# A change to a kernel

A Trainium2 kernel in raw Bass. Each change is traced through the code before it is run; then its result is given, and at the end why.

## The inputs

From the reference program:

~~~python
D_MODEL = 1024
BATCH = 1
SEQ = 512
DEPTH = 1
DEC_BATCH = 8
DEC_SEQ = 1
PAST_LEN = 2048
PAGE_SIZE = 128
D_MIX = 2 * D_MODEL
D_ATTN = D_MIX // 2
D_SSM = D_MIX - D_ATTN
MLA_HEADS = 8
QK_NOPE = 128
QK_ROPE = 64
V_HEAD = D_ATTN // MLA_HEADS
Q_RANK = 384
KV_RANK = 256
ROPE_THETA = 10000.0
SOFTMAX_SCALE = (QK_NOPE + QK_ROPE) ** -0.5
SSD_HEADDIM = 64
SSD_HEADS = D_SSM // SSD_HEADDIM
SSD_GROUPS = 2
HEADS_PER_GROUP = SSD_HEADS // SSD_GROUPS
D_STATE = 128
CONV_W = 4
CONV_DIM = D_SSM + 2 * SSD_GROUPS * D_STATE
CHUNK = 128
Q_BLOCK = 128
EPS = 1e-6
NEG_BIG = -1e30
SPLIT_POINTS = (Q_RANK,
                Q_RANK + KV_RANK,
                Q_RANK + KV_RANK + QK_ROPE,
                Q_RANK + KV_RANK + QK_ROPE + D_ATTN,
                Q_RANK + KV_RANK + QK_ROPE + D_ATTN + D_SSM,
                Q_RANK + KV_RANK + QK_ROPE + D_ATTN + D_SSM + CONV_DIM)
D_IN_PROJ = SPLIT_POINTS[-1] + SSD_HEADS
kernel_name = 'hymba_mla_ssd_decode_step'
~~~

The reference program's inputs, by name, type and shape:

~~~text
x_prompt: float32 [1, 512, 1024]
x_sample: float32 [8, 1, 1024]
cache_ckv: float32 [1, 160, 128, 256]
cache_krope: float32 [1, 160, 128, 64]
state_conv: float32 [1, 8, 3, 1536]
state_ssm: float32 [1, 8, 16, 64, 128]
page_table: int32 [8, 16]
norm_pre: float32 [1, 1024]
w_in: float32 [1, 1024, 4304]
q_a_norm: float32 [1, 384]
w_q_b: float32 [1, 384, 1536]
kv_a_norm: float32 [1, 256]
w_uk: float32 [1, 256, 8, 128]
w_uv: float32 [1, 256, 8, 128]
conv_w: float32 [1, 4, 1536]
conv_b: float32 [1, 1536]
dt_bias: float32 [1, 16]
a_log: float32 [1, 16]
d_skip: float32 [1, 16]
ssm_norm: float32 [1, 1024]
w_out: float32 [1, 2048, 1024]
norm_post: float32 [1, 1024]
~~~

## The kernel

This version passes the check below. Parts that the changes do not touch are left out, as marked.

~~~python
import concourse.bass as bass
from concourse import mybir
from contextlib import ExitStack
F = mybir.dt.float32
R = mybir.dt.float32r
I32 = mybir.dt.int32
ALU = mybir.AluOpType
ACT = mybir.ActivationFunctionType
AX = mybir.AxisListType
P = 128
D = 1024
NT, NB = 512, 8
TT = NT + NB
HALF = TT // 2
KD = D // P
H, NOPE, ROPE, VH = 8, 128, 64, 128
QR, KVR = 384, 256
SH, HD, GR, NS = 16, 64, 2, 128
CH, NCH = 128, 4
XT = 12
PAST, PAGE = 2048, 128
NPAGE = PAST // PAGE
PHYS = 160
SCALE = (NOPE + ROPE) ** -0.5
EPS = 1e-6
NEG = -1e30
# ... lines 27 to 33 stand in the diff
    UNIT0.append(_u)
    _u += {"in": 2, "qb": 4, "out": _it[3] if _it[0] == "out" else 0}[_it[0]]
UNIT0.append(_u)
NIN_UNITS = UNIT0[NIN]
NSTEP = 2 * NPAGE
SLOT = [divmod(16 * 19 + 3 + 32 * n // 3, 16) for n in range(NSTEP)]
VSLOT = [divmod(min(16 * 19 + 32 * (n + 1) // 3 + 10, 16 * NIN - 1), 16) for n in range(NSTEP - 1)]
C_PRE, C_QA, C_KV, C_CW, C_CB, C_D, C_SN, C_PN = 0, 8, 11, 13, 61, 73, 81, 89
NCOL = 97
M_ID, M_ONE, M_TRI, M_MQ, M_ML = range(5)
T_E0, T_E1, T_RQ, T_RK = range(4)
NORM_TILES = [8, 3, 2, 4, 4, 16]
NORM_WIDTH = [D, QR, KVR, 512, 512, D]
SQ0 = [sum(NORM_TILES[:i]) for i in range(7)]
SUMS = [3, 2, 1, 0, 0, 12]
SUM0 = [sum(SUMS[:i]) for i in range(7)]
INV0 = [0, 2, 4, 6, 6, 6]
SHARE = 5
LAST = ((0, 4), (4, 7), (7, 8))
NOUT = 16
# ... lines 54 to 68 stand in the diff
for _i, _it in enumerate(ITEMS[:NIN]):
    if _it[0] == "in" and TILES[_it[1]][0] in "zx":
        (ZT if TILES[_it[1]][0] == "z" else XI)[TILES[_it[1]][1]] = _i
TB = TT * 4
A_, B_, C_, D_, K_ = 0, 16 * TB, 32 * TB, 44 * TB, 56 * TB
F_ = K_ + 4 * TB
G_ = F_ + 24576
H_ = G_ + 36864
def build(nc, a):
    ctx = ExitStack()
    BASE = (nc.sbuf_base + 63) // 64 * 64
    def at(name, shape, dt, off):
        return nc.alloc_sbuf_tensor_at(name, shape, dt, offset=BASE + off).ap()
    def sem(name):
        return ctx.enter_context(nc.semaphore(name))
# ... lines 84 to 103 left out
    w_ukT = at("w_ukT", [P, H, KVR], F, B_ + 12 * TB)
# ... lines 105 to 115 left out
    outp = at("outp", [P, 8, TT], F, D_ + 8 * TB)
# ... lines 117 to 124 left out
    v = at("v", [P, NCH, H * VH], F, F_)
# ... lines 126 to 142 left out
    sq = [at("sq0", [P, TT], F, H_ + 3 * TB), at("sq1", [P, TT], F, H_ + 4 * TB)]
# ... lines 144 to 182 left out
    def col(c):
        return cols[:, c:c + 1]
    pm = ctx.enter_context(nc.psum_tensor("pm", [P, 4, 512], F))
# ... lines 186 to 207 left out
    a_xhi, a_whi, a_sq, a_rt = sem("xw_hi_done"), sem("w_hi_done"), sem("squares_done"), sem("roots_done")
# ... lines 209 to 226 left out
    p_acc, p_half, p_ss, p_aux = sem("acc_full"), sem("out_first_half_used"), sem("square_totals"), sem("aux_full")
    p_sc, p_tr, p_pv, p_pn = sem("page_scored"), sem("prob_transposed"), sem("o_lat_transposed"), sem("page_values_done")
    v_upd = sem("o_lat_updated")
    v_scaled, g_scaled, g_fin = sem("out_scaled"), sem("last_out_scaled"), sem("last_out_done")
    p_tot, g_xe, v_gs, v_sn = sem("group_total"), sem("x_to_end_done"), sem("sample_gated"), sem("sample_normed")
    g_sqg, g_gm = sem("group_squares_added"), sem("ssm_normed")
    p_x, p_b, p_cb, p_st, p_y = sem("xs_transposed"), sem("b_transposed"), sem("cb_full"), sem("state_full"), sem("y_full")
    p_bct, p_v, p_os, p_ring = sem("bc_transposed"), sem("v_full"), sem("o_sample_full"), sem("ring_full")
    p_s, p_o = sem("s_full"), sem("o_full")
    s_cols, s_rot, s_rows = sem("cols_loaded"), sem("rotations_loaded"), sem("rows_loaded")
    halves = [slice(0, HALF), slice(HALF, TT)]
    def slot(i):
        return i % 2 if i < NIN else (i - NIN + 2) % 4
    def loaded(i):
# ... lines 241 to 246 stand in the diff
        return [ITEM_QUADS[i]] if i in ITEM_QUADS else []
    def bank(use):
        return 1 + RING_AT[use] % 2
    def steps(i, r=None):
        return [n for n, (item, k) in enumerate(SLOT) if item == i and r in (None, k // 8)]
    def sums(i, r):
        return [n for n, (item, k) in enumerate(VSLOT) if item == i and k // 8 == r]
    def poff(qb):
        return P * qb * (qb + 1) // 2
    def toff(kb):
        return 512 * kb - P * kb * (kb - 1) // 2
    block = ctx.enter_context(nc.Block())
    @block.sync
    def _(sp):
        def load_item(i):
            it, s = ITEMS[i], slot(i)
            if i >= NIN + 4:
                sp.wait_ge(v_wlo, i - 3)
            elif i >= NIN + 2:
                sp.wait_ge(p_o, 4 * H)
            elif i >= NIN:
                sp.wait_ge(p_y, 8)
            elif i >= 2:
                sp.wait_ge(v_wlo, i - 1)
            if it[0] == "in":
                sp.dma_start(w_raw[s], a["w_in"][it[1]]).then_inc(s_wl[s], 16)
            elif it[0] == "qb":
                sp.dma_start(w_raw[s][:, 0:768], a["w_qb"][it[1]]).then_inc(s_wl[s], 16)
            else:
                sp.dma_start(w_raw[s], a["w_out"][it[2], it[4]]).then_inc(s_wl[s], 16)
# ... lines 277 to 333 left out
        def load_bcs(b):
            if b >= 2:
                sp.wait_ge(v_dot, 8 * (b - 1))
                sp.wait_ge(v_h, 8 * (b - 1))
            sp.dma_start(bcs[b % 2], bc_dram.rearrange("(k b) n -> b k n", b=NB)[b].partition_broadcast(P))\
              .then_inc(s_bcs[b % 2], 16)
# ... lines 340 to 354 left out
        sp.wait_ge(p_acc, NIN_UNITS)
        sp.wait_ge(v_ev, NIN_UNITS)
# ... lines 357 to 380 left out
        load_bcs(0)
        load_bcs(1)
# ... lines 383 to 396 left out
        load_bcs(2)
        store_state(0)
        store_state(1)
        sp.wait_ge(s_hs0, 32)
        sp.wait_ge(v_dot, 16)
        load_item(NIN)
        load_item(NIN + 1)
        load_bcs(3)
        sp.wait_ge(s_out, 48)
        load_bcs(4)
        load_bcs(5)
        load_item(NIN + 2)
        load_item(NIN + 3)
# ... lines 410 to 417 stand in the diff
            load_item(i)
            if i >= NIN + 20:
                store_state(i - NIN - 18)
        def store_out(h, m):
            if m < SHARE:
                sp.wait_ge(v_fin, SHARE * h + m + 1)
            else:
                sp.wait_ge(g_fin, (8 - SHARE) * h + m - SHARE + 1)
            sp.dma_start(a["o_y"][:, m, halves[h]], outp[:, m, halves[h]]).then_inc(s_out, 16)
        for i in range(NIN + 26, len(ITEMS)):
            load_item(i)
        for m in (0, 1, 5, 2, 3, 6, 4, 7):
            store_out(0, m)
        for n, (m0, m1) in enumerate(LAST):
            sp.wait_ge(v_fin, SHARE + n + 1)
            sp.dma_start(a["o_y"][:, m0:m1, halves[1]], outp[:, m0:m1, halves[1]]).then_inc(s_out, 16)
        sp.wait_ge(s_ssm, 16)
        sp.wait_ge(s_cv, 16)
        sp.wait_ge(s_hst, 16 * (NB - 2))
        sp.wait_ge(s_out, 16 * 14)
    @block.scalar
    def _(act):
        def hi(i):
# ... lines 441 to 449 stand in the diff
                act.wait_ge(p_y, 8)
            elif i >= 2:
                act.wait_ge(p_acc, UNIT0[i - 1])
            act.activation(w_hi[s][:, 0:n], w_raw[s][:, 0:n], ACT.Copy).then_inc(a_whi, 1)
        def square(inst, j, src):
            n, width = SQ0[inst] + j, NT if inst in (3, 4) else TT
            if inst == 0:
                act.activation((sqa, sqb)[j // 4][:, j % 4, :], src, ACT.Square).then_inc(a_sq, 1)
                return
            if inst in (3, 4):
                t = n - SQ0[3]
                act.wait_ge(p_st, 2 * NCH)
                if t >= 2:
                    act.wait_ge(g_sqg, (1, 1, 2, 3, 4, 4)[t - 2])
            else:
                need = SUM0[inst] + (max(j - 2, 1) if j >= 2 else 0)
                if need:
                    act.wait_ge(g_sq, need)
            act.activation(sq[n % 2][:, 0:width], src, ACT.Square).then_inc(a_sq, 1)
        def out_square(j):
            h, m = j // 8, j % 8
            if j == 0:
                act.wait_ge(g_sqg, 6)
            if m >= 2:
# ... lines 474 to 480 stand in the diff
        def root(inst, dst):
            for h in range(2):
                act.wait_ge(p_ss, (2 * inst if inst < 5 else 6) + h + 1)
                act.activation(dst[:, halves[h]], px[:, h, 0:HALF], ACT.Sqrt, bias=epsc, scale=1.0 / NORM_WIDTH[inst])\
                   .then_inc(a_rt, 1)
        def group_log(g):
            n = RING_AT["sum", g]
            act.wait_ge(p_ring, n + 1)
            act.activation((r_pre, sqs)[g][:, 0:NT], pm[:, bank(("sum", g)), :], ACT.Ln, bias=epsc, scale=1.0 / 512)\
               .then_inc(a_ring, 1)
        def group_factor(g):
            x = (r_pre, sqs)[g][:, 0:NT]
            act.wait_ge(a_ring, RING_AT["sum", g] + 1)
            act.activation(x, x, ACT.Exp, scale=-0.5).then_inc(a_inv, 1)
        def tap(t):
            act.wait_ge(v_ev, UNIT0[XI[t]] + 2)
            if t >= 2:
                act.wait_ge(a_silu, t - 1)
            act.activation(u[t % 2][:, 0:NT], xbc[:, t, 0:NT], ACT.Copy, scale=col(C_CW + 4 * t + 3)).then_inc(a_tap, 1)
        def silu_x(t):
            act.wait_ge(v_conv, t + 1)
            act.wait_ge(g_last, t + 1)
            act.activation(xbc[:, t, 0:NT], u[t % 2][:, 0:NT], ACT.Silu, bias=col(C_CB + t)).then_inc(a_silu, 1)
        def silu_z(t):
            act.wait_ge(v_ev, UNIT0[ZT[t]] + 2)
# ... lines 506 to 523 left out
        def x_high(k):
            act.wait_ge(s_x[k // 2], 16)
            act.activation(xw_hi[:, k, :], xraw[:, k, :], ACT.Copy, scale=col(C_PRE + k)).then_inc(a_xhi, 1)
# ... lines 527 to 543 left out
        for i in range(NIN):
# ... lines 545 to 548 left out
            if i + 2 < NIN:
                hi(i + 2)
# ... lines 551 to 561 left out
            if i == 6:
                root(2, r_kv)
                for k in range(3):
                    act.wait_ge(v_qa, k + 1)
                    act.activation(qn_hi[:, k, :], first[:, k, :], ACT.Copy, scale=col(C_QA + k)).then_inc(a_qhi, 1)
# ... lines 567 to 615 left out
        def copy_v(n):
            act.wait_ge(p_v, n + 1)
            act.activation(v[:, n % 4, 512 * (n // 4):512 * (n // 4) + 512], pm[:, 2 + n % 2, :], ACT.Copy).then_inc(a_v, 1)
        def copy_k(h):
# ... lines 620 to 622 left out
            act.activation(kn[:, h % 2, :], pm[:, bank(("k", h)), :], ACT.Copy).then_inc(a_ring, 1)
        def exps(h, b):
            n_ = 4 * h + b
            act.wait_ge(v_m, n_ + 1)
            if h >= 2:
                act.wait_ge(p_ring, RING_AT["t", h - 2, 3] + 1)
            i0, n, k = poff(b), P * (b + 1), 4 * (h % 2) + b
            act.activation(pr[:, h % 2, i0:i0 + n], px[:, n_ % 3, 0:n], ACT.Exp, bias=nmx[:, k:k + 1], accum_out=rsum[:, k:k + 1])\
               .then_inc(a_p, 1)
        def copy_pt(h, b):
            act.wait_ge(p_ring, RING_AT["t", h, b] + 1)
            if h:
                act.wait_ge(p_o, 4 * h + b - 3)
            act.activation(pt[:, toff(b):toff(b) + 512 - P * b], pm[:, bank(("t", h, b)), 0:512 - P * b], ACT.Copy)\
               .then_inc(a_ring, 1)
# ... lines 638 to 640 left out
        def ssm_high(t):
            act.wait_ge(g_gm, t + 1)
            act.activation(mix_hi[:, 8 + t, 0:NT], xbc[:, t, 0:NT], ACT.Copy, scale=col(C_SN + t)).then_inc(a_shi, 1)
# ... lines 644 to 650 left out
        for t in range(12, 16):
            silu_z(t)
        for n in range(8):
            copy_v(n)
            if 2 <= n <= 6:
                decays(n - 2)
        act.wait_ge(p_bct, 1)
        act.activation(u[1][0:32, 0:P], px[0:32, 3, 0:P], ACT.Copy).then_inc(a_bct, 1)
        exp_ea(0)
        exp_ea(1)
        act.wait_ge(s_dx, 64)
        act.activation(dxs[:, 1], dxs[:, 1], ACT.Exp).then_inc(a_dx, 1)
        copy_k(0)
# ... lines 664 to 676 stand in the diff
                decays(5)
                continue
            if s:
                mix_high(s - 1)
            if 1 <= s <= 3:
                exp_ea(2 * s)
                decays(4 * s + 2)
            if s + 2 < H:
# ... lines 685 to 692 stand in the diff
            if 1 <= s <= 4:
                gated_square(2 * s - 1)
            if 1 <= s <= 3:
                exp_ea(2 * s + 1)
# ... lines 697 to 709 stand in the diff
            if i + 3 < len(ITEMS):
                hi(i + 3)
# ... lines 712 to 725 stand in the diff
    def _(dve):
        order = [0]
        def link(ins):
            order[0] += 1
            ins.then_inc(v_order, 1)
            dve.wait_ge(v_order, order[0])
        def lo(i):
            s, n = slot(i), 768 if ITEMS[i][0] == "qb" else 1024
            dve.wait_ge(a_whi, i + 3)
            dve.tensor_tensor(w_lo[s][:, 0:n], w_raw[s][:, 0:n], w_hi[s][:, 0:n].bitcast(F), ALU.subtract)\
               .then_inc(v_wlo, 1)
        def evac(i):
            it = ITEMS[i]
            for r in range(UNIT0[i + 1] - UNIT0[i]):
# ... lines 740 to 744 left out
                n, h = UNIT0[i] + r, r % 2
                dve.wait_ge(p_acc, n + 1)
                src = pm[:, n % 4, 0:HALF]
                if it[0] == "in":
                    kind, k = TILES[it[1]]
                    dst = {"qa": lambda: first[:, k, :], "c": lambda: first[:, 3 + k, :], "kd": lambda: first[:, 5, :],
                           "z": lambda: z[:, k, :], "x": lambda: xbc[:, k, :]}[kind]()
                    if i < 3:
                        dve.tensor_copy(dst[:, halves[h]], src).then_inc(v_ev, 1)
                    else:
                        dve.tensor_tensor(dst[:, halves[h]], src, r_pre[:, halves[h]], ALU.mult).then_inc(v_ev, 1)
                else:
                    dve.tensor_scalar(q[:, 2 * it[1] + r // 2, halves[h]], src, SCALE, None, ALU.mult).then_inc(v_ev, 1)
        def inverse(inst, r, parts=(0, 1)):
            for h in parts:
                x = r[:, halves[h]]
# ... lines 761 to 763 left out
        def rope_k():
            for h in range(2):
                dve.wait_ge(p_aux, X_KR)
                dve.wait_ge(s_rot, 64)
                for src, tab, dst in ((px[:, h, 0:HALF], cosT, sq[0]), (px[:, 2 + h, 0:HALF], sinT, sq[1])):
                    last = dve.tensor_tensor(dst[:, halves[h]], src, tab[:, halves[h]], ALU.mult)
# ... lines 770 to 773 left out
            link(dve.tensor_tensor(krz[0][0:64, :], sq[0][0:64, :], sq[1][0:64, :], ALU.add))
            link(dve.tensor_tensor(krz[1][64:128, :], sq[0][64:128, :], sq[1][64:128, :], ALU.add))
        def rope_q(r):
            dve.wait_ge(p_aux, X_RQ + r)
            for h in range(2):
                last = dve.tensor_tensor(sq[0][:, halves[h]], px[:, 2 * (r % 2) + h, 0:HALF], sinT[:, halves[h]], ALU.mult)
# ... lines 780 to 784 left out
            dve.tensor_tensor(q[:, 8 + r, :], q[:, 8 + r, :], sq[0], ALU.add).then_inc(v_rq, 1)
            dve.wait_ge(v_rq, r + 1)
        def conv(t):
            dve.wait_ge(a_tap, t + 1)
            b = u[t % 2]
            for s in range(1, 4):
                last = dve.scalar_tensor_tensor(b[:, s:NT], xbc[:, t, 0:NT - s], col(C_CW + 4 * t + 3 - s), b[:, s:NT],
# ... lines 792 to 831 left out
        def x_low(k):
            dve.wait_ge(a_xhi, k + 1)
            dve.scalar_tensor_tensor(xw_lo[:, k, :], xraw[:, k, :], col(C_PRE + k), xw_hi[:, k, :].bitcast(F),
# ... lines 835 to 851 left out
        for j in range(1, 4):
            dve.wait_ge(a_sq, 4 + j + 1)
# ... lines 854 to 857 left out
        for i in range(NIN):
            evac(i)
            if i + 2 < NIN:
                lo(i + 2)
# ... lines 862 to 871 left out
            if i == 7:
                for k in range(3):
                    dve.wait_ge(a_qhi, k + 1)
                    dve.wait_ge(v_qa, k + 1)
                    dve.scalar_tensor_tensor(qn_lo[:, k, :], first[:, k, :], col(C_QA + k), qn_hi[:, k, :].bitcast(F),
                                             ALU.mult, ALU.subtract).then_inc(v_qlo, 1)
                inverse(2, r_kv)
                for k in range(2):
                    dve.scalar_tensor_tensor(ckv[:, k, :], first[:, 3 + k, :], col(C_KV + k), r_kv,
# ... lines 881 to 933 left out
            if i == 17:
                dve.wait_ge(p_aux, X_QL)
                dve.wait_ge(g_init, 7)
                for r in range(2):
                    link(dve.tensor_copy(qlp[:, r, :, 0:H].rearrange("p b h -> p h b"),
                                         px[:, 0, 64 * r:64 * r + 64].rearrange("p (h b) -> p h b", h=H)))
                dup = px[:, 1, 0:64].rearrange("p (h b) -> p h b", h=H)
                link(dve.tensor_copy(qrl[0:64, :, 0:H].rearrange("p b h -> p h b"), dup[0:64]))
                dve.tensor_copy(qru[64:128, :, 0:H].rearrange("p b h -> p h b"), dup[64:128]).then_inc(v_aux, 1)
# ... lines 943 to 957 left out
        def scaled_x(n):
            c, g = n // 2, n % 2
            dve.wait_ge(p_x, n + 1)
            dve.tensor_tensor(wide(xdt[:, c, 512 * g:512 * g + 512]), wide(pm[:, n % 2, :]), head_wide(dtt, c, g), ALU.mult)\
# ... lines 962 to 977 left out
        def y_pair(t):
            dve.wait_ge(p_y, t + 1)
            dve.wait_ge(a_ea, t + 1)
            link(dve.scalar_tensor_tensor(xbc[:, t, 0:NT], xbc[:, t, 0:NT], col(C_D + t), px[:, 3, :], ALU.mult, ALU.add))
            link(dve.tensor_tensor(yt[:, CH:NT], pm[:, 0, CH:NT], ea[:, t % 2, :], ALU.mult))
# ... lines 983 to 991 left out
        def dots(n):
            b, g = n // 2, n % 2
            state_update(n)
            dve.wait_ge(v_h, 4 * n + 4)
            link(dve.tensor_tensor(prod, hring[b][:, 4 * g:4 * g + 4, :], bcs[b % 2][:, 2 + g:3 + g, :].to_broadcast([P, 4, NS]), ALU.mult))
            dve.tensor_reduce(ys[:, 4 * g:4 * g + 4, b:b + 1], prod, AX.X, ALU.add).then_inc(v_dot, 4)
# ... lines 998 to 1004 left out
        def sample_norm():
# ... lines 1006 to 1012 left out
            dve.wait_ge(a_mhi, H + 1)
# ... lines 1014 to 1020 left out
        def inverse_sum(h, b):
            dve.wait_ge(a_p, 4 * h + b + 1)
            k = 4 * (h % 2) + b
            dve.reciprocal(rsum[:, k:k + 1], rsum[:, k:k + 1]).then_inc(v_rs, 1)
        def gated(h):
# ... lines 1026 to 1029 left out
            dve.tensor_tensor(b[:, 0:NT], pm[:, 3, :], z[:, h, 0:NT], ALU.mult).then_inc(v_mix, 1)
# ... lines 1031 to 1033 left out
        def ssm_low(t):
            dve.wait_ge(a_shi, t + 1)
            dve.scalar_tensor_tensor(mixlo_s[:, t, 0:NT], xbc[:, t, 0:NT], col(C_SN + t), mix_hi[:, 8 + t, 0:NT].bitcast(F),
                                     ALU.mult, ALU.subtract).then_inc(v_mlo, 1)
# ... lines 1038 to 1047 left out
        dve.tensor_tensor(z[:, 0:H, NT:TT], z[:, 0:H, NT:TT], px[:, 3, 128:192].rearrange("p (h b) -> p h b", h=H), ALU.mult)\
           .then_inc(v_os, 1)
        dve.wait_ge(v_os, 1)
        dve.tensor_copy(zs, z[:, 0:H, NT:TT]).then_inc(v_zs, 1)
        dve.wait_ge(a_cvs, 2)
        dve.wait_ge(a_dx, 1)
        dve.tensor_tensor(dxs[:, 0], xbc[:, 0:8, NT:TT], dxs[:, 0], ALU.mult).then_inc(v_dx, 1)
        dve.wait_ge(v_os, 1)
        for s in range(-1, H):
            h = s + 1
            for b in range(4):
                if h < H:
                    mask_max(h, b)
                if b == 0 and 2 <= s <= 3:
                    head(4 * s)
# ... lines 1063 to 1073 stand in the diff
            if s:
                mix_low(s - 1)
            else:
                dve.wait_ge(a_zh, 1)
                dve.tensor_tensor(mixlo_a[:, 0:H, NT:TT], zs, mix_hi[:, 0:H, NT:TT].bitcast(F), ALU.subtract)
                head(5)
            if 1 <= s <= 3:
                head(4 * s + 2)
                head(4 * s + 3)
            if s <= 3:
                y_pair(2 * s)
# ... lines 1085 to 1100 stand in the diff
            x = outp[:, m0:m1, halves[1]]
            dve.wait_ge(v_ev, NIN_UNITS + 8 + m1)
            dve.tensor_tensor(x, x, r_pre[:, halves[1]].unsqueeze(1).to_broadcast([P, m1 - m0, HALF]), ALU.mult).then_inc(v_scaled, 1)
            dve.wait_ge(v_scaled, SHARE + n + 1)
            dve.tensor_tensor(x, x, xres_g[:, m0:m1, halves[1]] if m1 < 8 else xres_u[:, halves[1]].unsqueeze(1), ALU.add)\
               .then_inc(v_fin, 1)
        def finish(h, m):
            x = outp[:, m, halves[h]]
            dve.wait_ge(v_ev, NIN_UNITS + 8 * h + m + 1)
            dve.tensor_tensor(x, x, r_pre[:, halves[h]], ALU.mult).then_inc(v_scaled, 1)
        def residual(h, m):
            x = outp[:, m, halves[h]]
            dve.wait_ge(v_scaled, SHARE * h + m + 1)
            dve.tensor_tensor(x, x, (xres_g[:, m] if m < 7 else xres_u)[:, halves[h]], ALU.add).then_inc(v_fin, 1)
        lo(NIN + 2)
        for i in range(NIN, len(ITEMS)):
            if i + 3 < len(ITEMS):
                lo(i + 3)
# ... lines 1119 to 1136 stand in the diff
        inverse(5, r_pre, (1,))
        for n in range(len(LAST)):
            finish_last(n)
    @block.gpsimd
    def _(pool):
        pool.memset(epsc, EPS).then_inc(g_init, 1)
        pool.memset(lsum, 1.0).then_inc(g_init, 1)
        pool.memset(qlp, 0.0).then_inc(g_init, 1)
        pool.memset(qrl, 0.0).then_inc(g_init, 1)
        pool.memset(qru, 0.0).then_inc(g_init, 1)
        pool.memset(dtw[:, 0, :], 0.0).then_inc(g_init, 1)
        for i in range(2):
            last = pool.memset(krz[i], 0.0)
# ... lines 1150 to 1152 left out
        def total(inst):
            for j in range(SUMS[inst]):
                pool.wait_ge(a_sq, SQ0[inst] + j + 2)
# ... lines 1156 to 1159 left out
                first_in = sq[SQ0[inst] % 2] if j == 0 else sqs
                pool.tensor_tensor(sqs, first_in, sq[(SQ0[inst] + j + 1) % 2], ALU.add).then_inc(g_sq, 1)
        for j in range(3):
            pool.wait_ge(a_sq, j + 2)
# ... lines 1164 to 1168 left out
        for t in range(XT):
            pool.wait_ge(v_ev, UNIT0[XI[t]] + 2)
# ... lines 1171 to 1196 left out
        def add_square(t):
            if t % 4 == 0:
                return
            pool.wait_ge(a_sq, SQ0[3] + t + 1)
            n = 3 * (t // 4) + t % 4 - 1
            if n == 3:
                pool.wait_ge(p_ring, RING_AT["sum", 0] + 1)
            if n:
                pool.wait_ge(g_sqg, n)
            pool.tensor_tensor(gacc, sq[SQ0[3] % 2][:, 0:NT] if t % 4 == 1 else gacc, sq[(SQ0[3] + t) % 2][:, 0:NT], ALU.add)\
                .then_inc(g_sqg, 1)
        def group_scale(t):
            pool.wait_ge(a_inv, t // 4 + 1)
            pool.tensor_tensor(xbc[:, t, 0:NT], xbc[:, t, 0:NT], (r_pre, sqs)[t // 4][:, 0:NT], ALU.mult).then_inc(g_gm, 1)
        for s in range(-1, H):
            h = s + 1
# ... lines 1213 to 1224 stand in the diff
                add_square(2 * s - 2)
            if 0 <= s <= 3:
                gate(2 * s)
            if 1 <= s <= 2:
                masked(4 * s + 4)
# ... lines 1230 to 1238 stand in the diff
            if j == 0:
                pool.wait_ge(p_ss, 6)
            pool.wait_ge(g_sq, SUM0[5] + 6 * h + j)
            pool.tensor_tensor(sqs[:, hs], sq[SQ0[5] % 2][:, hs] if j == 0 else sqs[:, hs],
                               sq[(SQ0[5] + j + 1) % 2][:, hs], ALU.add).then_inc(g_sq, 1)
        def out_finish(h, m):
            x, n = outp[:, m, halves[h]], (8 - SHARE) * h + m - SHARE
            if m == SHARE:
                pool.wait_ge(s_xr, 32)
                pool.wait_ge(v_r, INV0[5] + h + 1)
                pool.wait_ge(v_ev, NIN_UNITS + 8 * h + 8)
            pool.tensor_tensor(x, x, r_pre[:, halves[h]], ALU.mult).then_inc(g_scaled, 1)
            pool.wait_ge(g_scaled, n + 1)
            pool.tensor_tensor(x, x, (xres_g[:, m] if m < 7 else xres_u)[:, halves[h]], ALU.add).then_inc(g_fin, 1)
        for i in range(NIN, NIN + NOUT):
            m = (i - NIN) // 2
            if i % 2 and 1 <= m <= 6:
                out_add(0, m - 1)
        for m in range(SHARE, 8):
            out_finish(0, m)
        for j in range(6):
            out_add(1, j)
    @block.tensor
    def _(pe):
        def three(out, wl, wh, xl, xh, start, stop):
            pe.matmul(out, wl, xh, start=start, stop=False)
            pe.matmul(out, wh, xl, start=False, stop=False)
            return pe.matmul(out, wh, xh, start=False, stop=stop)
        def project(i):
            it, s = ITEMS[i], i % 2
            place = {SLOT[n][1]: n for n in steps(i)}
            pe.wait_ge(v_wlo, i + 1)
            if i == 10:
                pe.wait_ge(v_qlo, 3)
            for r in range(UNIT0[i + 1] - UNIT0[i]):
                n, h = UNIT0[i] + r, r % 2
                if n >= 4:
                    pe.wait_ge(v_ev, n - 3)
                nk = KD if it[0] == "in" else 3
                xl, xh = (xw_lo, xw_hi) if it[0] == "in" else (qn_lo, qn_hi)
                for k in range(nk):
                    c = slice(P * k, P * k + P) if it[0] == "in" else slice(P * (3 * (r // 2) + k), P * (3 * (r // 2) + k + 1))
                    last = three(pm[:, n % 4, 0:HALF], w_lo[s][:, c], w_hi[s][:, c], xl[:, k, halves[h]],
                                 xh[:, k, halves[h]], k == 0, k == nk - 1)
                    if k == nk - 1:
                        last.then_inc(p_acc, 1)
# ... lines 1285 to 1295 left out
        def first_two():
            for i, ks in ((0, range(4)), (1, range(4)), (0, (4, 5)), (1, (4, 5)), (0, (6, 7)), (1, (6, 7))):
                for k in ks:
# ... lines 1299 to 1302 left out
                    for h in range(2):
                        last = three(pm[:, 2 * i + h, 0:HALF], w_lo[i][:, c], w_hi[i][:, c], xw_lo[:, k, halves[h]],
                                     xw_hi[:, k, halves[h]], k == 0, k == KD - 1)
                        if k == KD - 1:
                            last.then_inc(p_acc, 1)
        def norm_total(inst):
# ... lines 1309 to 1314 left out
            for h in range(2):
                if inst == 0:
                    pe.matmul(px[:, h, 0:HALF], cm[:, M_ONE, :], sqb[:, 0, halves[h]], start=True, stop=False)
                pe.matmul(px[:, h, 0:HALF], cm[:, M_ONE, :], sqs[:, halves[h]], start=inst != 0, stop=True).then_inc(p_ss, 1)
        def out_norm_total(h):
            pe.wait_ge(g_sq, SUM0[5] + 6 * h + 6)
            pe.wait_ge(a_rt, 7)
            pe.matmul(px[:, h, 0:HALF], cm[:, M_ONE, :], sqs[:, halves[h]], start=True, stop=False)
            pe.wait_ge(a_sq, SQ0[5] + 8 * h + 8)
            pe.matmul(px[:, h, 0:HALF], cm[:, M_ONE, :], sq[(SQ0[5] + 7) % 2][:, halves[h]], start=False, stop=True).then_inc(p_ss, 1)
# ... lines 1325 to 1359 left out
        def extras(i):
# ... lines 1361 to 1364 left out
            if i == 7:
                pe.wait_ge(s_rot, 64)
                pe.wait_ge(a_rt, 6)
                for h in range(2):
                    pe.matmul(px[:, h, 0:HALF], rot[:, T_E1, :], first[:, 5, halves[h]], start=True, stop=True)
                    last = pe.matmul(px[:, 2 + h, 0:HALF], rot[:, T_RK, :], first[:, 5, halves[h]], start=True, stop=True)
# ... lines 1371 to 1392 left out
            if i in (15, 16):
                for r in (2 * (i - 15), 2 * (i - 15) + 1):
                    pe.wait_ge(v_ev, UNIT0[14 + r // 2] + 2 * (r % 2) + 2)
                    pe.wait_ge(v_aux, X_CK if r < 2 else X_RQ + r - 2)
                    for h in range(2):
                        last = pe.matmul(px[:, 2 * (r % 2) + h, 0:HALF], rot[:, T_RQ, :], q[:, 8 + r, halves[h]],
                                         start=True, stop=True)
                    last.then_inc(p_aux, 1)
            if i == 17:
                pe.wait_ge(v_rq, 4)
                pe.wait_ge(s_uk, 16)
                for r in range(2):
                    for h in range(H):
                        pe.matmul(px[:, 0, 64 * r + NB * h:64 * r + NB * h + NB], w_ukT[:, h, P * r:P * r + P],
                                  q[:, h, NT:TT], start=True, stop=True)
                for h in range(H):
# ... lines 1409 to 1441 left out
        def xs_t(n):
            c, g = n // 2, n % 2
            pe.wait_ge(v_ev, NIN_UNITS)
            if n >= 2:
                pe.wait_ge(v_xdt, n - 1)
            for k in range(4):
                last = pe.transpose(pm[:, n % 2, P * k:P * k + P], xbc[:, 4 * g + k, CH * c:CH * c + CH], cm[:, M_ID, :])
# ... lines 1449 to 1456 left out
        def values_up(n):
# ... lines 1458 to 1461 left out
            for r in range(2):
                last = pe.matmul(pm[:, 2 + n % 2, :], ckv[:, r, P * c:P * c + P], w_uv[k][:, r, :], start=r == 0, stop=r == 1)
            last.then_inc(p_v, 1)
        def y_pair(t):
# ... lines 1466 to 1476 left out
            for c in range(1, NCH):
                last = pe.matmul(pm[:, 0, CH * c:CH * c + CH], st[:, c - 1, P * t:P * t + P],
                                 xbc[:, 10 + g, CH * c:CH * c + CH], start=True, stop=True)
            last.then_inc(p_y, 1)
        def ring_bank(use):
            n = RING_AT[use]
            if n >= 2:
                pe.wait_ge(a_ring, n - 1)
            return pm[:, 1 + n % 2, :]
        def group_sum(g):
            out = ring_bank(("sum", g))
            pe.wait_ge(g_sqg, 3 * g + 3)
            pe.matmul(out, cm[:, M_ONE, :], gacc, start=True, stop=True).then_inc(p_ring, 1)
        def keys(h):
            out = ring_bank(("k", h))
            pe.wait_ge(s_ukl[h % 2], 16 * (h // 2 + 1))
# ... lines 1493 to 1503 stand in the diff
                pe.matmul(px[:, n % 3, 0:w], q[:, h, P * b:P * b + P], kn[:, h % 2, 0:w], start=True, stop=False)
                pe.matmul(px[:, n % 3, P * b:w], ident_r, mask_r, start=False, stop=False)
                pe.matmul(px[:, n % 3, 0:w], q[:, 8 + h // 2, P * b:P * b + P], krz[h % 2][:, 0:w], start=False, stop=True)\
                  .then_inc(p_s, 1)
        def probs_t(h, kb):
            out = ring_bank(("t", h, kb))
            for qb in range(kb, 4):
                pe.wait_ge(g_n, 4 * h + qb + 1)
                i0 = poff(qb) + P * kb
                last = pe.transpose(out[:, P * (qb - kb):P * (qb - kb) + P], pr[:, h % 2, i0:i0 + P], cm[:, M_ID, :])
            last.then_inc(p_ring, 1)
        def outs(h, kb):
# ... lines 1516 to 1519 left out
            pe.matmul(pm[:, 3, P * kb:NT], v[:, kb, VH * h:VH * h + VH], pt[:, toff(kb):toff(kb) + NT - P * kb],
# ... lines 1521 to 1532 left out
        keys(0)
        pe.wait_ge(a_v, 7)
        keys(1)
        pe.wait_ge(a_bct, 1)
        for h in range(H):
            for r in range(2):
                last = pe.matmul(px[:, 3, 128 + NB * h:128 + NB * h + NB], w_uv[h // 4][:, r, VH * (h % 4):VH * (h % 4) + VH],
                                 olT[:, r, :, :].rearrange("p g (j k) -> p (g j) k", j=4)[:, :, h],
                                 start=r == 0, stop=r == 1)
        last.then_inc(p_os, 1)
        pe.wait_ge(v_st, 2 * NCH)
        scores(0)
        pe.wait_ge(v_os, 1)
# ... lines 1546 to 1554 stand in the diff
                keys(h + 2)
            outs(h, 0)
            probs_t(h, 2)
            outs(h, 1)
            probs_t(h, 3)
            outs(h, 2)
# ... lines 1561 to 1571 stand in the diff
            if (h, m, kk) == (1, 0, 1):
                pe.wait_ge(v_mlo, 17)
            xl = (mixlo_a, mixlo_s)[k2]
            for k in range(8):
                if (i, k) in FIRST_NEEDS:
                    pe.wait_ge(v_mlo, FIRST_NEEDS[i, k])
                c = slice(P * k, P * k + P)
# ... lines 1579 to 1589 stand in the diff
def laid_out(x_prompt, x_sample, cache_ckv, cache_krope, state_conv, state_ssm, page_table, norm_pre, w_in,
             q_a_norm, w_q_b, kv_a_norm, w_uk, w_uv, conv_w, conv_b, dt_bias, a_log, d_skip, ssm_norm, w_out,
             norm_post):
    import numpy as np
    f = np.float32
    out = {}
    def tiles(m):
        return m.reshape(-1, P, m.shape[-1]).transpose(1, 0, 2)
    out["xT"] = tiles(np.concatenate([x_prompt[0], x_sample[:, 0]]).T)
    w = w_in[0]
    o = np.cumsum([0, QR, KVR, ROPE, 1024, 1024, 1536, SH])
    qa, c, kr, za, zs, xx, dt = (w[:, o[i]:o[i + 1]] for i in range(7))
    kd = np.concatenate([dt, np.zeros((D, 48), f), kr], 1)
    source = {"qa": qa, "c": c, "kd": kd, "z": np.concatenate([za, zs], 1), "x": xx}
    out["w_in"] = np.stack([tiles(source[k][:, P * j:P * j + P]).reshape(P, -1) for k, j in TILES])
    wq = w_q_b[0].reshape(QR, H, NOPE + ROPE)
# ... lines 1606 to 1609 left out
    out["w_uk"] = w_uk[0].reshape(2, P, H, NOPE).transpose(1, 2, 0, 3)
# ... lines 1611 to 1675 left out
~~~

## The check

Each version is built for the chip and then run in the instruction-level simulator with its race detector on. The run must end, and the outputs must be finite and agree with the reference within bounds. A version can fail by a data race, a semaphore race, a deadlock, NaN or inf, wrong values, a read of memory that it has not written, or a refusal by the build. The simulator fills memory that was never written with NaN and refuses most reads of bytes that still belong to an earlier tile. The race detector takes semaphore waits and drains, with what follows from them, as order. Queue order serves between TensorE's matmuls and transposes, except in the row-tile case below; on another engine it does not order a compute instruction's write after an earlier compute instruction's read, whatever the distance. It also counts as data races, when nothing orders them, two engines on one PSUM bank and 32-partition quadrant, reads included; two matmuls from different row tiles of one tiling mode into one bank and quadrant; and two Pool instructions in which different Q7 cores both read or both write the same 16 partitions, the cores being counted from each operand's start partition. A wait on an engine's compute instruction covers its earlier compute instructions. Most reads of SBUF or PSUM bytes last written under another tensor's name are refused, padding included.

## Change 1, to the kernel above

~~~diff
--- before.py
+++ after.py
@@ -27,7 +27,9 @@
 TILES = ([("qa", k) for k in range(3)] + [("c", k) for k in range(2)] + [("kd", 0)]
          + [("z", k) for k in range(4)] + [("x", k) for k in range(XT)] + [("z", k) for k in range(4, 16)])
 ITEMS = ([("in", j) for j in range(10)] + [("qb", j) for j in range(6)] + [("in", j) for j in range(10, 34)]
-         + [("out", h, m, k, 1 - k if h == 0 else k) for h in range(2) for m in range(8) for k in range(2)])
+         + [("out", 0, m, k, 1 - k) for m in range(8) for k in range(2)]
+         + [("out", 1, m, k, k) for k in range(2) for m in range(4)]
+         + [("out", 1, m, k, k) for m in range(4, 8) for k in range(2)])
 NIN = 40
 UNIT0, _u = [], 0
 for _it in ITEMS:
@@ -54,15 +56,15 @@
 TOT0 = [0, 2, 4, 6, 6, 7]
 RING = [("k", 0), ("k", 1)]
 for _h in range(H):
-    RING += [("t", _h, 0), ("t", _h, 1)] + ([("k", _h + 2)] if _h + 2 < H else []) + [("t", _h, 2), ("t", _h, 3)]
-    RING += [("sum", _h // 2 - 1)] if _h in (3, 5) else []
+    RING += [("t", _h, 0), ("t", _h, 1)] + [("sum", 1)] * (_h == 5) + ([("k", _h + 2)] if _h + 2 < H else []) + [("t", _h, 2), ("t", _h, 3)]
+    RING += [("sum", 0)] * (_h == 3)
 RING_AT = {use: n for n, use in enumerate(RING)}
-SLOT_QUADS = {1: {3: 0}, 2: {3: 1}, 3: {3: 2}, 4: {3: 3}, 5: {3: 4, 4: 5}, 6: {3: 6, 4: 7}, 7: {1: 8, 3: 9}}
-ITEM_QUADS = {NIN + 2 * n: 10 + n for n in range(6)}
-FIRST_NEEDS = {(NIN, 0): 13, (NIN, 6): 14, (NIN, 7): 15, (NIN + 1, 7): 16}
-GROUP_SCALE = {4: (0, 1), 5: (2, 3), 6: (4, 5), 7: (6, 7)}
-SSM_HIGH = {5: (0, 1), 6: (2, 3), 7: (4, 5, 6, 7)}
-SSM_LOW = {5: (0, 1), 6: (2, 3), 7: (4, 5), 8: (6, 7)}
+SLOT_QUADS = {1: {3: 0}, 2: {3: 1}, 3: {3: 2}, 4: {2: 3}, 5: {2: 4, 4: 5}, 6: {2: 6, 4: 7}}
+ITEM_QUADS = {NIN + 2 * n: 8 + n for n in range(8)}
+FIRST_NEEDS = {(NIN, 0): 12, (NIN, 6): 14, (NIN, 7): 15, (NIN + 1, 7): 16}
+GROUP_SCALE = {4: {4: (0, 1)}, 5: {1: (2,), 2: (3,)}, 6: {0: (4,), 1: (5,), 3: (6, 7)}}
+SSM_HIGH = {5: {3: (0, 1)}, 6: {3: (2, 3), 4: (4, 5)}, 7: {0: (6, 7)}}
+SSM_LOW = {5: (0, 1), 6: (2, 3, 4, 5), 7: (6, 7)}
 (X_KR, X_DT, X_AC, X_ACT, X_CK, X_RQ, X_QL, X_SELF) = (1, 2, 3, 4, 5, 6, 10, 11)
 ZT = {}
 XI = {}
@@ -241,6 +243,8 @@
         if i < NIN:
             return 16 * (i // 2 + 1)
         return 16 * ((i - NIN) // 4 + 1 + (NIN // 2 if slot(i) < 2 else 0))
+    def unit(i):
+        return NIN_UNITS + 8 * ITEMS[i][1] + ITEMS[i][2]
     def quads(s, b):
         return [SLOT_QUADS[s][b]] if b in SLOT_QUADS.get(s, ()) else []
     def item_quads(i):
@@ -410,8 +414,8 @@
         sp.dma_start(xres_g, a["xT"][:, 0:7]).then_inc(s_xr, 16)
         for i in range(NIN + 4, NIN + 18):
             load_item(i)
-            if i in (NIN + 4, NIN + 8):
-                load_bcs(6 + (i - NIN - 4) // 4)
+            if i in (NIN + 12, NIN + 16):
+                load_bcs(6 + (i - NIN - 12) // 4)
         sp.wait_ge(v_mlo, 16)
         sp.dma_start(xres_u, a["xT"][:, 7]).then_inc(s_xr, 16)
         for i in range(NIN + 18, NIN + 26):
@@ -441,9 +445,9 @@
             s, n = slot(i), 768 if ITEMS[i][0] == "qb" else 1024
             act.wait_ge(s_wl[s], loaded(i))
             if i >= NIN + 4 and ITEMS[i - 4][3] == 0:
-                act.wait_ge(p_half, (i - 4 - NIN) // 2 + 1)
+                act.wait_ge(p_half, sum(it[3] == 0 for it in ITEMS[NIN:i - 3]))
             elif i >= NIN + 4:
-                act.wait_ge(p_acc, UNIT0[i - 3])
+                act.wait_ge(p_acc, unit(i - 4) + 1)
             elif i >= NIN + 2:
                 act.wait_ge(p_o, 4 * H)
             elif i >= NIN:
@@ -474,7 +478,7 @@
                 act.wait_ge(g_sq, SUM0[5] + 6 * h + max(m - 2, 1))
             elif h:
                 act.wait_ge(p_ss, 7)
-            act.activation(sq[(SQ0[5] + j) % 2][:, halves[h]], pm[:, UNIT0[NIN + 2 * j] % 4, 0:HALF], ACT.Square).then_inc(a_sq, 1)
+            act.activation(sq[(SQ0[5] + j) % 2][:, halves[h]], pm[:, (NIN_UNITS + j) % 4, 0:HALF], ACT.Square).then_inc(a_sq, 1)
         def out_root(h):
             act.wait_ge(p_ss, 7 + h)
             act.activation(r_pre[:, halves[h]], px[:, h, 0:HALF], ACT.Sqrt, bias=epsc, scale=1.0 / D).then_inc(a_rt, 1)
@@ -664,13 +668,24 @@
         copy_k(1)
         for s in range(-1, H):
             h = s + 1
-            for b in range(4):
+            for b in range(4) if s < 4 else range(3):
                 if h < H:
                     exps(h, b)
-                if s >= 0 and b >= 2:
+                if 0 <= s < 4 and b >= 2:
                     copy_pt(s, b - 2)
                 if b == 1 and 1 <= s <= 4:
                     gated_square(2 * s - 2)
+            if s >= 4:
+                for t in SSM_HIGH.get(s, {}).get(0, ()):
+                    ssm_high(t)
+                copy_pt(s, 0)
+                copy_pt(s, 1)
+                if s == 5:
+                    group_log(1)
+                elif h < H:
+                    exps(h, 3)
+                else:
+                    hi(NIN + 1)
             if s < 0:
                 act.wait_ge(v_zs, 1)
                 act.activation(mix_hi[:, 0:H, NT:TT], zs, ACT.Copy).then_inc(a_zh, 1)
@@ -685,8 +700,13 @@
                 copy_k(s + 2)
             if 1 <= s <= 3:
                 decays(4 * s + 3)
+            for t in SSM_HIGH.get(s, {}).get(3, ()):
+                ssm_high(t)
             copy_pt(s, 2)
             copy_pt(s, 3)
+            if s == 5:
+                group_factor(1)
+                exps(h, 3)
             for b in range(5):
                 for n in quads(s + 1, b):
                     state_decay(n)
@@ -697,13 +717,13 @@
             if 1 <= s <= 2:
                 decays(4 * s + 4)
                 decays(4 * s + 5)
-            for t in SSM_HIGH.get(s, ()):
+            if s == 3:
+                group_log(0)
+                group_factor(0)
+            for t in SSM_HIGH.get(s, {}).get(4, ()):
                 ssm_high(t)
-            if s in (3, 5):
-                group_log(s // 2 - 1)
-                group_factor(s // 2 - 1)
-            if s in (5, 6):
-                hi(NIN + s - 5)
+            if s == 6:
+                hi(NIN)
         mix_high(H - 1)
         hi(NIN + 2)
         for i in range(NIN, len(ITEMS)):
@@ -712,14 +732,14 @@
             for n in item_quads(i):
                 state_decay(n)
             if ITEMS[i][3] == 1:
-                act.wait_ge(p_acc, UNIT0[i + 1])
-                out_square((i - NIN) // 2)
-            if i == NIN + NOUT - 1:
+                act.wait_ge(p_acc, unit(i) + 1)
+                out_square(unit(i) - NIN_UNITS)
+            if i == NIN + NOUT + 1:
                 act.wait_ge(p_tot, 1)
                 act.activation(r_pre[:, 0:GR * NB], px[:, 0, 0:GR * NB], ACT.Sqrt, bias=epsc, scale=1.0 / 512).then_inc(a_rt, 1)
                 act.wait_ge(v_sn, 1)
                 act.activation(mix_hi[:, 8:16, NT:TT], gs, ACT.Copy).then_inc(a_mhi, 1)
-            if i == NIN + NOUT + 3:
+            if i == NIN + NOUT + 5:
                 out_root(0)
         out_root(1)
     @block.vector
@@ -1063,11 +1083,11 @@
                     head(4 * s + 1)
                 if b == 1 and 1 <= s <= 4:
                     y_pair(2 * s - 1)
+                if h < H and b:
+                    inverse_sum(h, b - 1)
                 for n in quads(s, b):
                     dots(n)
-                if h < H and b:
-                    inverse_sum(h, b - 1)
-            if h < H:
+            if h < H and s != 5:
                 inverse_sum(h, 3)
             if s < 0:
                 continue
@@ -1085,16 +1105,17 @@
             if s == H - 1:
                 for t in SSM_LOW[s]:
                     ssm_low(t)
+                lo(NIN + 1)
             gated(s)
-            for n in quads(s, 4):
-                dots(n)
+            if s == 5:
+                inverse_sum(h, 3)
             if s < H - 1:
                 for t in SSM_LOW.get(s, ()):
                     ssm_low(t)
-            if s in (5, 6):
-                lo(NIN + s - 5)
-        for t in SSM_LOW[8]:
-            ssm_low(t)
+            for n in quads(s, 4):
+                dots(n)
+            if s == 6:
+                lo(NIN)
         mix_low(H - 1)
         def finish_last(n):
             m0, m1 = LAST[n]
@@ -1119,18 +1140,18 @@
             _, h, m, kk, _ = ITEMS[i]
             for n in item_quads(i - 1):
                 dots(n)
-            if i == NIN + NOUT - 4:
+            if i == NIN + NOUT:
                 sample_gate()
             if kk == 1:
                 dve.wait_ge(a_sq, SQ0[5] + 8 * h + m + 1)
-                dve.tensor_scalar(outp[:, m, halves[h]], pm[:, UNIT0[i] % 4, 0:HALF], col(C_PN + m), None, ALU.mult)\
+                dve.tensor_scalar(outp[:, m, halves[h]], pm[:, unit(i) % 4, 0:HALF], col(C_PN + m), None, ALU.mult)\
                     .then_inc(v_ev, 1)
-            if i == NIN + NOUT - 1:
+            if i == NIN + NOUT + 1:
                 sample_norm()
-            if i == NIN + NOUT + 4:
+            if i == NIN + NOUT + 6:
                 inverse(5, r_pre, (0,))
                 dve.wait_ge(s_xr, 32)
-            done = i - NIN - NOUT - 5
+            done = i - NIN - NOUT - 7
             if 0 <= done < SHARE:
                 finish(0, done)
                 residual(0, done)
@@ -1213,12 +1234,11 @@
             if 1 <= s <= 3:
                 masked(4 * s + 2)
                 masked(4 * s + 3)
-            if s == 7:
-                for t in GROUP_SCALE[s]:
-                    group_scale(t)
             for b in range(4):
                 if h < H:
                     norm(h, b)
+                for t in GROUP_SCALE.get(s, {}).get(b, ()):
+                    group_scale(t)
                 if b == 1 and 1 <= s <= 4:
                     gate(2 * s - 1)
             if 1 <= s <= 4:
@@ -1230,9 +1250,8 @@
                 masked(4 * s + 5)
             if 1 <= s <= 4:
                 add_square(2 * s - 1)
-            if 4 <= s <= 6:
-                for t in GROUP_SCALE[s]:
-                    group_scale(t)
+            for t in GROUP_SCALE.get(s, {}).get(4, ()):
+                group_scale(t)
         def out_add(h, j):
             hs = halves[h]
             pool.wait_ge(a_sq, SQ0[5] + 8 * h + j + 2)
@@ -1493,11 +1512,11 @@
             for r in range(2):
                 last = pe.matmul(out, w_uk[:, h % 2, r, :], ckv[:, r, 0:NT], start=r == 0, stop=r == 1)
             last.then_inc(p_ring, 1)
-        def scores(h):
+        def scores(h, bs=range(4)):
             pe.wait_ge(a_ring, RING_AT["k", h] + 1)
             if h == 0:
                 pe.wait_ge(a_mask, 2)
-            for b in range(4):
+            for b in bs:
                 n, w = 4 * h + b, P * (b + 1)
                 if n >= 3:
                     pe.wait_ge(a_p, n - 2)
@@ -1546,9 +1565,13 @@
         pe.wait_ge(a_v, 8)
         for h in range(H):
             if h + 1 < H:
-                scores(h + 1)
+                scores(h + 1, range(4) if h < 4 else range(3))
             probs_t(h, 0)
             probs_t(h, 1)
+            if 4 <= h < H - 1:
+                scores(h + 1, (3,))
+            if h == 5:
+                group_sum(1)
             if h < 4:
                 y_pair(2 * h)
             if h + 2 < H:
@@ -1561,11 +1584,11 @@
             outs(h, 3)
             if h < 4:
                 y_pair(2 * h + 1)
-            if h in (3, 5):
-                group_sum(h // 2 - 1)
+            if h == 3:
+                group_sum(0)
         for i in range(NIN, len(ITEMS)):
             s, (_, h, m, kk, k2) = slot(i), ITEMS[i]
-            n = UNIT0[i]
+            n = unit(i)
             pe.wait_ge(v_wlo, i + 1)
             if kk == 0 and n >= NIN_UNITS + 4:
                 pe.wait_ge(v_ev, n - 3)
@@ -1579,11 +1602,11 @@
                 last = three(pm[:, n % 4, 0:HALF], w_lo[s][:, c], w_hi[s][:, c], xl[:, k, halves[h]],
                              mix_hi[:, 8 * k2 + k, halves[h]], kk == 0 and k == 0, kk == 1 and k == 7)
             last.then_inc(p_acc if kk == 1 else p_half, 1)
-            if i == NIN + NOUT - 1:
+            if i == NIN + NOUT + 1:
                 pe.wait_ge(v_gs, 1)
                 pe.matmul(px[:, 0, 0:GR * NB], cm[:, M_ONE, :], gsum.rearrange("p g b -> p (g b)"), start=True, stop=True)\
                   .then_inc(p_tot, 1)
-            if i == NIN + NOUT + 2:
+            if i == NIN + NOUT + 4:
                 out_norm_total(0)
         out_norm_total(1)
     return ctx
~~~

### Trace

1. The diff, hunk by hunk.
- ITEMS: for h=1, items +16..+19 are (1,0..3,k0), +20..+23 are (1,0..3,k1), then (1,4..7) in pairs.
- RING: ("sum",1) moves after ("t",5,1). Tables SLOT_QUADS, ITEM_QUADS, FIRST_NEEDS, GROUP_SCALE, SSM_HIGH and SSM_LOW change.
- unit(i) is new. It sets the pm bank and the `p_acc`/`v_ev` numbers.
- Sync: load_bcs(6), (7) go after items +12, +16.
- Scalar: `p_half`/`p_acc` targets, out_square bank, exps(h,3), group_log/factor(1), ssm_high, hi(NIN), hi(NIN+1), the sample step at +17, out_root(0) at +21.
- Vector: dots, inverse_sum(6,3), ssm_low, lo(NIN), lo(NIN+1), sample_gate +16, sample_norm +17, inverse(5) +22, finish from +23.
- Pool: group_scale is spread over b.
- Tensor: scores split for h>=4, group_sum(1) earlier, unit(i), p_tot after +17, out_norm_total(0) after +20.

2. Output units. NIN_UNITS = 34*2 + 6*4 = 92, so unit(+0)=92 (bank 0) and (1,0..3) give 100..103, banks 0..3. Can four open groups spoil each other? Each has its own bank, and start is only `kk == 0 and k == 0`. Item +16 waits `v_ev` 97 (unit 96, bank 0); item +19 waits `v_ev` 100 (unit 99, bank 3); +24 is unit 104 and waits 101. The DVE evacuation itself waits `a_sq`, so the ScalarE read of the bank is over too. The kk=1 items go m=0..3, so `p_acc` and `v_ev` still count in unit order.

3. Reuse of w_hi. hi(+20) waits `p_half` for ITEMS[NIN:+17]: 8 from h=0 plus one gives 9, exactly item +16. hi(+23) wants 12, item +19. hi(+24) looks at item +20 with kk=1 and waits `p_acc` 101, that item. hi(+28) follows item +24 through `p_half` 13. Each target names the last reader of the slot. load_item(i) still waits `v_wlo` i-3, which is lo(i-4).

4. Ring order. PE for h=5 runs t0, t1, scores(6,3), sum1, k7, t2, t3. ScalarE runs copy_pt(5,0), copy_pt(5,1), group_log(1), copy_k(7), copy_pt(5,2), copy_pt(5,3). RING lists the same order, so `a_ring` and `p_ring` numbers match. group_sum(1) needs `g_sqg` 6, which Pool reaches at s=4 with add_square(7). For h=3 the sum stays last on both sides.

5. The split scores. For h=4, PE issues scores(5,0..2), probs_t(4,0), probs_t(4,1), scores(5,3). ScalarE at s=4 does exps(5,0..2), both copies, exps(5,3). Can DVE block at mask_max(5,3)? Score 23 waits `a_p` 21, exps(5,0), already issued; probs_t(4,*) wants `g_n` 20 from Pool s=3. No cycle. At s=7 `h < H` is false and hi(NIN+1) runs instead.

6. s=5 special case. exps(6,3) follows copy_pt(5,3), and inverse_sum(6,3) follows gated(5). gated(5) needs outs(5,3), which needs copy_pt(5,3), issued before exps(6,3). Pool norm(6,3) stays blocked until then, but does ScalarE need Pool meanwhile? ssm_high(0,1) needs `g_gm` 2 from the end of Pool s=4. PE for h=6 needs `a_p` 28 at score 30, and exps(6,3) waits on nothing later. `v_rs` order stays 6,0..6,3 then 7,0.

7. SSM factors. group_scale(2) and (3) run at Pool s=5, b=1 and 2, with `a_inv` 1 from s=3. group_scale(4) at s=6 b=0 waits `a_inv` 2, given by group_factor(1) at ScalarE s=5. ssm_high(4,5) at s=6 end wants `g_gm` 6, after norm(7,1), whose inverse_sum(7,1) DVE issues at b=2. ssm_high(6,7) at s=7 wants 8, after norm(7,3), and inverse_sum(7,3) is issued in DVE s=6 before gated(6). All forward.

8. FIRST_NEEDS. `v_mlo`, taking one count per mix_low (its body is left out): s=5 ends at 5+2=7; s=6 at 8+4=12; s=7 gives mix_low(6) 13, ssm 6 is 14, ssm 7 is 15, mix_low(7) is 16. Item +0 reads mixlo_s k=0..5 under 12, k=6 under 14, k=7 under 15. Item +1 reads head 7 under 16. The table agrees.

9. lo(NIN+1) before gated(7): it waits for hi(NIN+1), behind copy_pt(7,0) and copy_pt(7,1). Those need `p_o` 25 and 26, outs(6,0) and outs(6,1), not gated(7). `v_wlo` stays in order: NIN, NIN+1, NIN+2. w_raw for both comes after `v_dot` 16, quads 0..3, done at s=4 b=2.

10. Quads and bcs. Slots give 0..7 and items 8..15, none missing. load_bcs(3) waits 16 before dots(6) at s=6; load_bcs(4) waits 24, met at s=5 b=4; load_bcs(5) waits 32, met by dots(7). dots(12) runs in DVE iteration +9. load_bcs(6) sits after load_item(+12), which needs `v_wlo` from lo(+8), iteration +5, and `v_dot` 40, met at +3. dots(14) is at +13; load_bcs(7) sits after load_item(+16), needing lo(+12) at iteration +9 and `v_dot` 48 at +7. Neither load waits for its own consumer.

11. dots(15) is in iteration +15, sample_gate in +16, PE waits `v_gs` after +17, ScalarE takes `p_tot` at +17, DVE sample_norm at +17 after lo(+20). hi(+20) waits for its weight load and for item +16. `(1, 0, 1)` is now +20 and waits `v_mlo` 17. Items +16..+19 use k2=0, mixlo_a, whose sample columns were written at s=0 ahead of later DVE signals. ScalarE waits `v_sn` before out_root(0) overwrites r_pre.

12. Norm of the first half. out_norm_total(0) follows +20 and needs `a_rt` 7 (ScalarE +17). out_square(8) at ScalarE +20 waits `p_ss` 7, which PE raises after item +20 without needing that square. out_root(0) is at +21, inverse at +22, finish(0,0..4) at +23..+27, inside the 32 items, so `v_scaled` reaches 5 before finish_last.

13. Later life of hring, prod and bcs: dots now run beside outp m=5 and 6. The addresses of those buffers and the bodies of state_decay and store_state are left out; no printed line shows an overlap.

14. Forecast. The count changes all agree on the printed lines, and no cycle was found. The riskiest new access is the four groups of (1,0..3) held open in pm banks 0..3; `pe.wait_ge(v_ev, n - 3)` with n = unit(i) closes it. A pass is expected, with the hidden aliases as remaining doubt.

Verdict before the run: it passes the check (chance of passing: 83 in 100).

### Result

The version deadlocked.

~~~text
DeadlockException: Deadlock detected!
simulate(): machine quiescent with 8 timeline(s) still parked — deadlock:
  Core 0: DVE waits for ACT, ACT waits for PL, PL waits for DVE.
  Core 0: DVE is stuck at I-4080 (TensorScalarPtr, kernel.py:1147): squares_done (Sem152) is 31 and must be >= 32. ACT I-2535 (Activation, kernel.py:481) would add 1, but ACT is stuck at it; 5 more instructions would add to it.
  Core 0: ACT is stuck at I-2535 (Activation, kernel.py:481): squares_used (Sem207) is 12 and must be >= 13. PL I-4405 (TensorTensor, kernel.py:1261) would add 1, but comes 8 instructions after I-4392, where PL is stuck; 5 more instructions would add to it.
  Core 0: PL is stuck at I-4392 (EventSemaphore, just before kernel.py:1269): norm_factor_done (Sem174) is 6 and must be >= 7. DVE I-4082 (Reciprocal, kernel.py:782) would add 1, but comes 1 instruction after I-4080, where DVE is stuck; 1 more instruction would add to it.
  Core 0: SP is stuck at I-1395 (DMACopy, kernel.py:280): w_lo_done (Sem173) is 66 and must be >= 67. DVE I-4086 (TensorTensor, kernel.py:755) would add 1, but comes 3 instructions after I-4080, where DVE is stuck; 5 more instructions would add to it.
  Core 0: PE is stuck at I-8775 (EventSemaphore, just before kernel.py:1283): w_lo_done (Sem173) is 66 and must be >= 67. DVE I-4086 (TensorTensor, kernel.py:755) would add 1, but comes 3 instructions after I-4080, where DVE is stuck; 5 more instructions would add to it.
~~~

## Trying a fix

DVE waits for `squares_done` 32 = 21+8+2+1: the evacuation of unit (1,2), now item +22. ScalarE's `out_square(10)` wants `squares_used` 6+6+1 = 13, which Pool's `out_add(1, 0)` gives after `out_finish(0, 5)`. Pool is held there on `norm_factor_done` 7, given by `inverse(5, r_pre, (0,))`. The changed line `if i == NIN + NOUT + 6:` puts that call after the evacuation in iteration +22, closing the cycle. Before, (1,2) was evacuated at +21 and the inverse ran at +20. SP and PE only wait for the later `lo(NIN + 26)`. A repair must issue the inverse before unit (1,2)'s evacuation and after (1,1)'s, whose square precedes `out_root(0)` on ScalarE at +21. Iteration +21 does this; ScalarE's root already precedes `out_square(10)`, and `finish` from +23 may stay.

~~~diff
--- before.py
+++ after.py
@@ -1149,5 +1149,5 @@
             if i == NIN + NOUT + 1:
                 sample_norm()
-            if i == NIN + NOUT + 6:
+            if i == NIN + NOUT + 5:
                 inverse(5, r_pre, (0,))
                 dve.wait_ge(s_xr, 32)
~~~

At +21 DVE has evacuated (1,1), so the inverse waits only for `out_root(0)`, which needs `p_ss` 7 and `out_square(9)`. PE raises `p_ss` after item +20, and `lo(NIN + 21)` ran at +18. Pool then gets count 7, adds squares 8 and 9, and releases square 10. No semaphore total changes. The remaining risk is a race or an alias that the deadlock hid, likely around hring, prod and outp, whose addresses are partly left out. Chance of passing: 85 in 100.

The patched version passed the check.

The run confirms that the earlier inverse breaks the ring and that no race or alias shows in the check; the patched version was not run on a chip. The patch cures the fault. It puts `lo(NIN + 25)`, which came before the inverse, behind it.

"A repair must issue the inverse before" is too strong: Pool's queue order alone ties `g_sq` 13 to `v_r` 7. "and after (1,1)'s" is too strong as well: `out_square(9)` precedes the root on ScalarE, but in the printed lines neither waits for the evacuation of (1,1). "waits only for `out_root(0)`" rests on left-out lines.

## Why change 1 failed

A queue runs in order, so a step moved behind a wait deadlocks if that wait needs the step's own increment, directly or through other engines. Here the later inverse put such a wait in front. The order of Pool's tail was the same before the change; the inverse's place ahead of (1,2)'s evacuation protected it.

By the code's own semaphores a chip would hang too (not run); the Trainium skill's page on debugging hangs lists unsatisfiable semaphore waits as a cause.

The trace in hindsight. Step 12 went wrong. It placed "inverse at +22, finish(0,0..4) at +23..+27" and checked that these fit inside the 32 items. It did not ask what VectorE waits for earlier in iteration +22, nor who needs the inverse.

Both answers stand in printed lines: the `a_sq` wait under `if kk == 1:` comes ahead of the inverse, and in Pool's tail `for m in range(SHARE, 8):` precedes the loop of `out_add(1, j)`. Before the run it had to be assumed that `v_r` counts the inverses, since the end of `inverse` is left out; the message, which names a Reciprocal as the missing increment, bears it out.

Step 12 did test one such edge, `out_square(8)` against `p_ss` 7, but took no later square. No step visited `out_add` or `out_finish`, whose text is unchanged. Step 14's "no cycle was found" therefore rested on a search that skipped Pool's tail.

To carry over. When a change moves an engine's step to a later iteration or reorders the items around it, list the waits that now precede it on that queue and follow each through the other engines, unchanged loops included, to see whether any needs the moved step's own increment.
